# Two-layer context/latent trunk: gated delta scan, latent attention and gated FFN

A Trainium2 kernel in Tile, and a series of changes to it. Each change is traced through the code, then its result is given.

The kernel traces generators for a 256-token context and a 512-token latent stream over two layers; `weave` interleaves them by rank and by cost clocks for TensorE and VectorE, and names in `done` hold a generator back. `gdn_pre` stages the delta-rule operands in 1,024-column `g4` tiles, `gdn_scan` consumes them, and attention and `ffn` follow. Weights stream through small raw rings and are split into high and low F32R halves, so that `gemm` uses three matmuls per block. Tile derives the semaphores from reads and writes, and the slots come from fixed counts in `BUFS`, `RAWS` and `PSB`. The order in which `weave` steps the generators is therefore the order in which tiles of one tag claim their slots.

## The inputs

The reference program's inputs, by name, type and shape:

~~~text
x: float32 [1, 512, 1024]
c: float32 [1, 1024]
ctx: float32 [1, 256, 1024]
c_ctx: float32 [1024]
w_mod: float32 [2, 1024, 6144]
b_mod: float32 [2, 6144]
norm1_g: float32 [2, 1024]
norm2_g: float32 [2, 1024]
w_in: float32 [2, 1024, 2496]
conv_w: float32 [2, 5, 1536]
a_log: float32 [2, 2, 8]
dt_bias: float32 [2, 2, 8]
gdn_norm_g: float32 [2, 64]
q_norm_g: float32 [2, 256]
w_uq: float32 [2, 256, 768]
kv_norm_g: float32 [2, 128]
w_ukv: float32 [2, 128, 1024]
w_out: float32 [2, 1024, 1024]
w_gate: float32 [2, 1024, 2816]
w_up: float32 [2, 1024, 2816]
w_down: float32 [2, 2816, 1024]
final_norm_g: float32 [1024]
~~~

## The kernel

This version passes the check below. Parts that the changes do not touch are left out, as marked.

~~~python
from contextlib import ExitStack
from functools import partial
from types import SimpleNamespace
import numpy as np
import concourse.bass as bass
import concourse.tile as tile
from concourse import mybir
from concourse._compat import with_exitstack
F32 = mybir.dt.float32
F32R = mybir.dt.float32r
I32 = mybir.dt.int32
AF = mybir.ActivationFunctionType
ALU = mybir.AluOpType
AX = mybir.AxisListType
PSUM = bass.MemoryType.PSUM
DRAM = bass.MemoryType.DRAM
P = 128
D = 1024
KD = 8
NC_ = 256
NL = 512
T = NC_ + NL
DEPTH = 2
HID = 2816
NH = 22
EPS = 1e-6
GRID_W = 64
GROUPS = ((0, 4), (4, 4), (8, 4), (12, 4), (16, 3), (19, 3))
SLOT = 776
C_ID, C_BLK1, C_TRIF, C_TRIB, C_SEL, C_MSK, C_ONE, C_BLKM, C_QB = 0, 128, 256, 384, 512, 520, 524, 525, 527
NCONST = 529
B_MOD, N1, N2, CW, AL, DT, GN, QN, KN, FN = 0, 48, 56, 64, 124, 132, 140, 141, 143, 144
NSMALL = 152
CTX = SimpleNamespace(n=NC_, nch=4, off=0, mi=1, h="m", t="tc", w="f")
LAT = SimpleNamespace(n=NL, nch=8, off=NC_, mi=0, h="hx", t="t", w="w")
BUFS = {"hx": 16, "m": 12, "g4": 16, "hd": 7, "t": 4, "ox": 7, "kc": 4, "tc": 3, "st": 1}
WIDTH = {"hx": 512, "m": 512, "g4": 1024, "hd": 512, "t": 516, "ox": 512, "kc": 256, "tc": 260, "st": 512}
RAWS = {"w": 2, "f": 3}
PSB = {"A": 2, "M": 1, "F": 1, "B": 2, "C": 2}
CHUNK_AT = {("tail", 0): 0, ("ckv", 0): 17, ("cq", 0): 18, ("cq", 1): 19}
CHUNK_AT.update({(m, j): 1 + 4 * j + i for j in range(4) for i, m in enumerate("kqvz")})
PACE = {("lat_chain", 1): 0.6, ("mla_prep", 1): 1.5}
class Stream:
    def __init__(self, gen, rank):
        self.gen, self.rank, self.t, self.wait = gen, rank, 0.0, None
def weave(streams):
    live = [Stream(g, r) for r, g in streams]
    clock = [0.0, 0.0]
    now = 0.0
    while live:
        ready = []
        for s in live:
            if s.wait is not None and s.wait():
                s.wait = None
                s.t = max(s.t, now)
            if s.wait is None:
                ready.append(s)
        s = min(ready, key=lambda r: (max(r.t, clock[0]), r.rank, r.t))
        r = next(s.gen, None)
        if r is None:
            live.remove(s)
        elif callable(r):
            s.wait = r
        else:
            end = s.t + r[0]
            for i, c in enumerate(r[1:]):
                clock[i] = max(clock[i], s.t) + c
                end = max(end, clock[i])
            s.t = end
            now = max(now, s.t)
@with_exitstack
def trunk_kernel(ctx, tc, xin, cc, wmod, small, win, wuq, wuk, wuv, wout, wgu, wdn, cst, rope, out):
    nc = tc.nc
    V, A, G, PE = nc.vector, nc.scalar, nc.gpsimd, nc.tensor
    def pool(name, bufs=1, space=None):
        kw = {} if space is None else {"space": space}
        return ctx.enter_context(tc.tile_pool(name=name, bufs=bufs, **kw))
# ... lines 78 to 83 left out
    uid = [0]
    def nm(s):
        uid[0] += 1
        return f"{s}_{uid[0]}"
    def slot(tag, dt=F32, w=None):
        width = WIDTH[tag]
        t = sp.tile([P, width], dt, name=nm(tag), tag=tag, bufs=BUFS[tag])
        return t[:, 0:w or width]
    def ps(tag):
        return pp.tile([P, 512], F32, name=nm("ps" + tag), tag=tag, bufs=PSB[tag])
    def sm(shape, tag, dt=F32, bufs=1):
        return mp.tile(shape, dt, name=nm(tag), tag=tag, bufs=bufs)
    def tt(out, a, b, op=ALU.mult, e=None):
        (e or V).tensor_tensor(out=out, in0=a, in1=b, op=op)
    def ts(out, a, s1, s2=None, op0=ALU.mult, op1=ALU.add, e=None):
        if s2 is None:
            (e or V).tensor_scalar(out=out, in0=a, scalar1=s1, scalar2=None, op0=op0)
        else:
            (e or V).tensor_scalar(out=out, in0=a, scalar1=s1, scalar2=s2, op0=op0, op1=op1)
    def stt(out, a, s, b, op0, op1):
        V.scalar_tensor_tensor(out=out, in0=a, scalar=s, in1=b, op0=op0, op1=op1)
    def act(out, a, f, **kw):
        A.activation(out, a, f, **kw)
    def cpy(out, a):
        act(out, a, AF.Copy)
    MUL, ADD, SUB = ALU.mult, ALU.add, ALU.subtract
    cct = cp.tile([P, KD, 2], F32, name="cct")
    nc.sync.dma_start(out=cct, in_=cc)
    cst_t = cp.tile([P, NCONST], F32, name="cst")
# ... lines 113 to 125 left out
    ident_r = cp.tile([P, P], F32R, name="ident_r")
    cpy(ident_r, ident)
    smalls, gh = [], []
    for l in range(DEPTH):
        t = cp.tile([P, NSMALL], F32, name=f"small{l}")
# ... lines 131 to 134 left out
    sc = cp.tile([P, KD, 32], F32, name="sc")
# ... lines 136 to 139 left out
    def raw_tile(ring):
        return wp.tile([P, 512], F32, name=nm(ring + "r"), tag=ring + "r", bufs=RAWS[ring])
    def load_w(src, n, ring):
# ... lines 143 to 147 left out
        for a in range(0, n, 512):
# ... lines 149 to 151 left out
            hi = wp.tile([P, 512], F32R, name=nm(ring + "h"), tag=ring + "h", bufs=2)[:, 0:m]
            lo = wp.tile([P, 512], F32R, name=nm(ring + "l"), tag=ring + "l", bufs=2)[:, 0:m]
# ... lines 154 to 156 left out
        return halves
    def split(src, hi, lo):
        cpy(hi, src)
        tt(lo, src, hi, SUB)
    def gemm(w, xs, o, a=0, n=None):
        nk = len(xs)
        cnt = 0
        for k in range(nk):
            hi, lo = w[k // 4]
            wk = slice((k % 4) * P, (k % 4) * P + P)
            for ww, xx in ((hi, xs[k][0]), (hi, xs[k][1]), (lo, xs[k][0])):
                PE.matmul(o, ww[:, wk], xx if n is None else xx[:, a:a + n], start=cnt == 0, stop=cnt == 3 * nk - 1)
                cnt += 1
    def gemm_f32(w, xs, o):
        for k, x_ in enumerate(xs):
            PE.matmul(o, w[:, k * P:k * P + P], x_, start=k == 0, stop=k == len(xs) - 1)
    def pipelined(items, load, use, depth=1):
        items = list(items)
        q = []
        for i in range(min(depth, len(items))):
            q.append(load(items[i]))
        for i, it in enumerate(items):
            if i + depth < len(items):
                q.append(load(items[i + depth]))
            yield use(it, q.pop(0))
    def pair(st, tag=None):
        if st is CTX:
            t = slot(tag or "m", F32R)
            return t[:, 0:NC_], t[:, NC_:]
        return slot(tag or "hx", F32R), slot(tag or "hx", F32R)
    def load_x(st, src):
        xs = []
        for i in range(0, KD, 2):
            t = slot("m" if st is CTX else "g4")
            v = t.rearrange("p (k t) -> p k t", k=2)
            nc.sync.dma_start(out=v, in_=src[i:i + 2].rearrange("k p t -> p k t"))
            xs += [v[:, 0, :], v[:, 1, :]]
        return xs
    def spill(xs, dst):
        for i, x_ in enumerate(xs):
            nc.gpsimd.dma_start(out=dst[i], in_=x_)
    class Mod:
        def __init__(self, l):
            self.l = l
            self.t = sm([P, 48, 2], "mod", bufs=2)
            self.al = sm([P, 2, KD, 2], "al", bufs=2)
            self.units = [(g, k) for g in range(3) for k in range(KD)]
            self.ps = None
        def load(self, g, k, tag):
            w = WIDTH[tag]
            parts = []
            for a in range(0, 2048, w):
                t = slot(tag)
                nc.sync.dma_start(out=t, in_=wmod[self.l, k * P:(k + 1) * P, 2048 * g + a:2048 * g + a + w])
                parts += [t[:, b:b + 512] for b in range(0, w, 512)]
            return parts
        def ticks(self, n, tag):
            todo = [self.units.pop(0) for _ in range(n)]
            parts = self.load(*todo[0], tag)
            for i, u in enumerate(todo):
                nxt = self.load(*todo[i + 1], tag) if i + 1 < n else None
                yield 2.5, 0, 0
                self.unit(*u, parts)
                parts = nxt
                yield 1, 0.92, 0.1
        def unit(self, g, k, parts):
# ... lines 223 to 237 left out
            b = smalls[l][:, B_MOD + 16 * g:B_MOD + 16 * g + 16].rearrange("p (j i) -> p i j", j=4)
            tt(o, pt[:, 0:32].rearrange("p (i j r) -> p i j r", i=4, j=4), b.unsqueeze(3).to_broadcast([P, 4, 4, 2]), ADD)
            for i, gg, scale, gain in ((0, 0, 8, N1), (1, 2, 32, N2)):
                if gg == g:
                    ts(self.al[:, i], self.t[:, scale:scale + 8, :], 1.0, op0=ADD)
                    tt(self.al[:, i], self.al[:, i], smalls[l][:, gain:gain + KD].unsqueeze(2).to_broadcast([P, KD, 2]))
    def rsqrt(q, n, tag):
        y, t = sm([P, n], tag + "y"), sm([P, n], tag + "t")
        ts(y.bitcast(I32), q.bitcast(I32), -0.5, 1597463007.0)
        ts(q, q, -0.5)
        for _ in range(3):
            tt(t, y, y)
            tt(t, t, q)
            stt(y, t, 1.5, y, ADD, MUL)
        return y
    def rms_rows(st, chunks, scale, tag):
        n = st.n
        nk = len(chunks)
        pc = ps(tag)[:, 0:n]
        acc = None
        for k, c in enumerate(chunks):
            sq = slot(st.t, w=n)
            act(sq, c, AF.Square)
            if k and k < nk - 1:
                tt(acc, acc, sq, ADD)
            else:
                acc = sq
            if k >= nk - 2:
                PE.matmul(pc, ones_k.to_broadcast([P, P]), acc, start=k == max(nk - 2, 0), stop=k == nk - 1)
        q, y, t = (slot(st.t, w=n) for _ in range(3))
        ts(q, pc, -0.5 * scale, -0.5 * EPS)
        act(y, q, AF.Ln, scale=-2.0)
        act(y, y, AF.Exp, scale=-0.5)
        act(t, y, AF.Square)
        tt(t, t, q)
        stt(y, t, 1.5, y, ADD, MUL)
        return y
    def modulated(st, xs, al, modt, shift, tag, native=False):
        pr = rms_rows(st, xs, 1.0, tag)
        i = st.mi
        hs = []
        if native:
            for k in range(0, KD, 2):
                t = slot("m")
                for o in (0, 1):
                    h = t[:, NC_ * o:NC_ * o + NC_]
                    stt(h, xs[k + o], al[:, k + o, i:i + 1], pr, MUL, MUL)
                    act(h, h, AF.Identity, bias=modt[:, shift + k + o, i:i + 1])
                    hs.append(h)
            return hs
        for k in range(KD):
            t = slot(st.t, w=st.n)
            hi, lo = pair(st)
            stt(t, xs[k], al[:, k, i:i + 1], pr, MUL, MUL)
            act(hi, t, AF.Identity, bias=modt[:, shift + k, i:i + 1])
            stt(lo, t, modt[:, shift + k, i:i + 1], hi, ADD, SUB)
            hs.append((hi, lo))
        return hs
    def gates(l, st, ab):
# ... lines 297 to 353 left out
        scr = dp.tile([2, u, 64], F32, name=nm("gscr"), tag=nm("gscr"))
        nc.gpsimd.dma_start(out=scr.rearrange("h u i -> u h i"), in_=gt.rearrange("u (h i) -> u h i", h=2))
        return dict(eg=eg, gl=gl, ekl=ekl, gcb=gcb, scr=scr)
    def silu2(dst, src, th):
        act(th, src, AF.Tanh, scale=0.5)
        stt(dst, th, 1.0, src, ADD, MUL)
    def conv(l, st, p, chunk, dst):
        n = st.n
        raw = slot(st.t, w=n + 4)
        G.memset(raw[:, 0:2], 0.0)
        G.memset(raw[:, n + 2:n + 4], 0.0)
        cpy(raw[:, 2:n + 2], p)
        cw = smalls[l][:, CW + 5 * chunk:CW + 5 * chunk + 5]
        ts(dst, raw[:, 0:n], cw[:, 0:1])
        for j in range(1, 5):
            stt(dst, raw[:, j:j + n], cw[:, j:j + 1], dst, MUL, ADD)
        silu2(dst, dst, raw[:, 0:n])
    def st_tile():
        return slot("st")
    def u3(t):
        return t.rearrange("p (c i) -> p c i", i=64)
    U = 16
    def gdn_pre(l, st, hjs, kf, qf, vf, gt, res):
        ekl, gcb, scr = gt["ekl"], gt["gcb"], gt["scr"]
        nch = st.nch
        def u0(d):
            return (4 * d + hjs[0]) * nch
        def col(t, d):
            return t[:, u0(d):u0(d) + U]
        full = qf is not None
        gb = [slot("g4") for _ in range(2)]
        kt = slot("g4")
        qg = [slot("g4") for _ in range(2)] if full else []
        qk = [slot("g4") for _ in range(2)] if full else []
        for t in [kt] + qg + qk:
            G.memset(t[:, 0:1], 0.0)
        for d in range(2):
            t = gb[d]
            for hp in range(2):
                src = scr[hp, u0(d):u0(d) + U, :].rearrange("u i -> (u i)")
                nc.gpsimd.dma_start(out=t[64 * hp:64 * hp + 64, :], in_=src.partition_broadcast(64))
        yield 4, 0, 0
        ssq = sm([P, U], "ssq")
        def turned(f, a):
            pt = ps("B")
            for c in range(8):
                for hp in range(2):
                    s = slice(64 * hp, 64 * hp + 64)
                    PE.matmul(pt[s, 64 * c:64 * c + 64], u3(f)[s, a + c, :], ident[s, s], start=True, stop=True)
            return pt
        for a in (0, 8):
            pt = turned(kf, a)
            cpy(kt[:, 64 * a:64 * a + 512], pt)
            sq = st_tile()
            act(sq, pt, AF.Square)
            V.reduce_sum(out=ssq[:, a:a + 8], in_=u3(sq), axis=AX.X)
            yield 2, 1, 0.7
        ts(ssq, ssq, 4 * EPS, op0=ADD)
        lw = sm([P, U], "lw")
        act(lw, ssq, AF.Ln)
        rr = sm([P, U], "rr")
        act(rr, lw, AF.Exp, scale=-0.5)
        t1 = sm([P, U], "rt1")
        tt(t1, rr, rr)
        tt(t1, t1, ssq)
        ts(t1, t1, -0.5, 1.5)
        tt(rr, rr, t1)
        sv = sm([P, U], "sv")
        stt(sv, rr, 0.5, ssq, MUL, MUL)
        rw = sm([P, U], "rw")
        tt(rw, rr, rr)
        yield 4, 0, 1.4
        for a in (0, 8):
            pt = turned(vf, a)
            tt(u3(vf)[:, a:a + 8, :], u3(pt), sv[:, a:a + 8].unsqueeze(2).to_broadcast([P, 8, 64]))
            yield 2, 1, 0.6
        vs = vf
        kws = []
        for d in range(2):
            if full:
                act(qg[d], gb[d], AF.Exp)
            for hp in range(2):
                s = slice(64 * hp, 64 * hp + 64)
                G.affine_select(out=u3(gb[d])[s], in_=u3(gb[d])[s], compare_op=ALU.is_ge, fill=-1e30, base=0,
                                pattern=[[0, U], [1 if d == 0 else -1, 64]], channel_multiplier=-1 if d == 0 else 1)
            dc = sm([P, U], "dc")
            tt(dc, col(gcb, d), lw, ADD)
            tt(u3(gb[d]), u3(gb[d]), dc.unsqueeze(2).to_broadcast([P, U, 64]), SUB)
            act(gb[d], gb[d], AF.Exp)
            kw = sm([P, U], "kw", bufs=4)
            tt(kw, col(ekl, d), rw)
            kws.append(kw)
            yield 4, 0, 1.6
        qe = None
        if full:
            qe = sm([P, U], "qe", bufs=2)
            sq = qk[0]
            act(sq, qf, AF.Square)
            pt = ps("B")
            for c in range(U // 2):
                PE.matmul(pt[:, 2 * c:2 * c + 2], sq[:, P * c:P * c + P], blk_q, start=True, stop=True)
            ts(qe, pt[:, 0:U], 1.0, 256 * EPS * EPS)
        nz = 1 if qf is None else 2
        nb = 8 // nz
        for b in range(0, U, nb):
            pt = ps("B")
            pv = pt.rearrange("p (c z i) -> p c z i", z=nz, i=64)
            for c in range(nb):
                for z, f in enumerate((kf, qf)[0:nz]):
                    for hp in range(2):
                        s = slice(64 * hp, 64 * hp + 64)
                        PE.matmul(pv[s, c, z, :], u3(kf)[s, b + c, :], u3(f)[s, b + c, :], start=True, stop=True)
            for d in range(2):
                if nz == 2:
                    tt(u3(qk[d])[:, b:b + nb], pv[:, :, 1, :], u3(gb[d])[:, b:b + nb])
                tt(u3(gb[d])[:, b:b + nb], pv[:, :, 0, :], u3(gb[d])[:, b:b + nb])
            yield 3, 1, 1.6
        if qf is not None:
            for d in range(2):
                tt(qg[d], qf, qg[d], e=G)
        bm = gb
        bd, L, M = (slot("g4") for _ in range(3))
        G.memset(bd[:, 0:1], 0.0)
        G.memset(L[:, 0:1], 0.0)
        G.memset(M, 0.0)
        G.memset(M[:, 0:1024:33], 1.0)
        b3 = bd.rearrange("p (u i) -> p u i", i=32)
        stt(b3[:, 0:U, :], u3(bm[0])[:, :, 32:64], m1, u3(bm[0])[:, :, 0:32], MUL, ADD)
        bt = st_tile()
        stt(bt.rearrange("p (u i) -> p u i", i=32), u3(bm[1])[:, :, 0:32], m0, u3(bm[1])[:, :, 32:64], MUL, ADD)
        V.transpose(out=bd[:, 512:1024], in_=bt)
        L3 = L.rearrange("p (i j) -> p i j", j=32)
        V.transpose(out=L3, in_=bd.rearrange("p (u i) -> p i u", i=32))
        M3 = M.rearrange("p (i j) -> p i j", j=32)
        tmp = slot("st", w=256)
        for r in range(31):
            n, m = 31 - r, r + 1
            t3 = tmp[:, 0:n * m].rearrange("p (a b) -> p a b", b=m)
            tt(t3, L3[:, r + 1:32, r:r + 1].to_broadcast([P, n, m]), M3[:, r:r + 1, 0:m].to_broadcast([P, n, m]))
            tt(M3[:, r + 1:32, 0:m], M3[:, r + 1:32, 0:m], t3, SUB)
            yield 1, 0, 0.5
# ... lines 495 to 511 left out
        for c in range(U):
            for hp in range(2):
                r0, r1 = 64 * hp, 64 * hp + 32
                PE.matmul(zv[r0:r0 + 32, c, :], z3[r1:r1 + 32, c, :], X1[r1:r1 + 32, c, :], start=True, stop=True, tile_position=(r1, r0))
                PE.matmul(zv[r1:r1 + 32, c, :], z3[r0:r0 + 32, c, :], X2[r0:r0 + 32, U + c, :], start=True, stop=True, tile_position=(r0, r1))
        vv = gb
        act(u3(vv[0])[:, :, 0:32], X1[:, 0:U, :], AF.Identity, scale=m0)
        act(u3(vv[0])[:, :, 32:64], X1[:, 0:U, :], AF.Identity, scale=m1)
        stt(u3(vv[0])[:, :, 32:64], zv, nm0, u3(vv[0])[:, :, 32:64], MUL, ADD)
        act(u3(vv[1])[:, :, 0:32], X2[:, U:2 * U, :], AF.Identity, scale=m0)
        act(u3(vv[1])[:, :, 32:64], X2[:, U:2 * U, :], AF.Identity, scale=m1)
        stt(u3(vv[1])[:, :, 0:32], zv, nm1, u3(vv[1])[:, :, 0:32], MUL, ADD)
        yield 6, 2, 2
        ke, W, ks = (bd, L), (M, vs), vv
        us = (kf, qf if full else slot("g4"))
        nh = len(hjs)
        for d in range(2):
            tt(u3(ke[d]), u3(kt), col(gt["eg"], d).unsqueeze(2).to_broadcast([P, U, 64]))
        for dst, lh, rh in ((us, vv, (vs, vs)), (W, ke, vv)):
            for a in range(0, U, 4):
                pt = ps("B")
                pv = pt.rearrange("p (n d i) -> p n d i", d=2, i=64)
                for q in range(4):
                    n, hi = divmod(a + q, nh)
                    for d in range(2):
                        c = hi * nch + (nch - 1 - n if d else n)
                        for hp in range(2):
                            s = slice(64 * hp, 64 * hp + 64)
                            PE.matmul(pv[s, q, d, :], u3(lh[d])[s, c, :], u3(rh[d])[s, c, :], start=True, stop=True)
                cpy(dst[a // 8][:, P * (a % 8):P * (a % 8) + 512], pt)
                yield 1.5, 0.6, 0.2
        for d in range(2):
            tt(u3(ks[d]), u3(kt), kws[d].unsqueeze(2).to_broadcast([P, U, 64]))
        res.update(us=us, W=W, ks=ks, qg=qg, qk=qk, qe=qe)
        yield 3, 0, 2.2
    carry = {}
    def gdn_scan(l, st, hjs, pre, gt, o_ts):
        gl = gt["gl"]
        us, W, ks, qg, qk, qe = (pre[n] for n in ("us", "W", "ks", "qg", "qk", "qe"))
        nch, nh = st.nch, len(hjs)
        bw = P * nh
        hs = [slice(64 * hp, 64 * hp + 64) for hp in range(2)]
        def block(ts_, n):
            w = bw * n
            return ts_[w // 1024][:, w % 1024:w % 1024 + bw]
        def v4(t):
            return t.rearrange("p (h d i) -> p h d i", d=2, i=64)
        if nh == 2:
            bank = ps("C")
            ws, kv = bank[:, 0:bw], bank[:, bw:]
# ... lines 562 to 564 left out
        def state(n):
            return v4(block(W, n - 1)) if n else S0
        def unit(hi, n, d):
            return hi * nch + (nch - 1 - n if d else n)
        def out_chunk(ob, hi, off, c):
            o = ob[:, off + 64 * c:off + 64 * c + 64]
            mm = []
            for d, n in ((0, c), (1, nch - 1 - c)):
                S = state(n)
# ... lines 574 to 581 left out
        for n in range(nch):
            last = n == nch - 1
            S = state(n)
# ... lines 585 to 639 left out
    mrs = [slice(96 - 64 * hp, 128 - 64 * hp) for hp in range(2)]
    def load_rope(rows=slice(0, P)):
        ct, st_ = slot("t"), slot("t")
        nc.sync.dma_start(out=ct[rows, 0:NL], in_=rope[rows, 0:NL])
        nc.sync.dma_start(out=st_[rows, 0:NL], in_=rope[rows, NL:])
        return ct[:, 0:NL], st_[:, 0:NL]
    def mla_norm(l, st, xs, scale, gn, tag):
        pr = rms_rows(st, xs, scale, tag)
        res = []
# ... lines 649 to 659 left out
    def keys(st, kr):
        n = st.n
        mk = (lambda: slot("kc", F32R)) if st is CTX else (lambda: slot("hx", F32R))
        K = [(mk(), mk()) for _ in range(2)]
# ... lines 664 to 680 left out
    def values(l, kvs, ring, ptag, blk):
        wv = load_w(wuv[l], 512, ring)[0]
        nt = sum(st.n // P for st, _ in kvs)
        per = WIDTH[blk] // 192
        tiles = []
        for i in range(-(-4 * nt // per)):
            t = slot(blk, w=192 * per)
            G.memset(t, 1.0)
            tiles.append(t.rearrange("p (b z e) -> p b z e", z=3, e=64))
        i = 0
        for st, kv in kvs:
            for a in range(0, st.n, P):
                pv = ps(ptag)
                for n, (x_, w) in enumerate(((kv[0], wv[0]), (kv[0], wv[1]), (kv[1], wv[0]))):
                    PE.matmul(pv, x_[:, a:a + P], w, start=n == 0, stop=n == 2)
                j = 0
                while j < 4:
                    b = (4 * i + j) % per
                    m = min(4 - j, per - b)
                    cpy(tiles[(4 * i + j) // per][:, b:b + m, 0:3:2, :], pv[:, P * j:P * j + P * m].rearrange("p (j z e) -> p j z e", j=m, z=2))
                    j += m
                i += 1
        return {(i, j): tiles[(4 * i + j) // per][:, (4 * i + j) % per] for i in range(nt) for j in range(4)}
# ... lines 704 to 722 left out
    def fill_rope(l, j, Q, qrh):
        for hp in range(2):
            h = 2 * j + hp
            for i in range(2):
                nc.gpsimd.dma_start(out=Q[hp][i][rrs[hp]], in_=qrh[i][32 * (h % 4):32 * (h % 4) + 32])
    def mla_ctx(l, cqh, kv, K, zero, yt):
        n = NC_
        Q = [pair(CTX) for _ in range(2)]
# ... lines 731 to 792 left out
    def qk_set(zero):
        kb = slot("g4", F32R).rearrange("p (h z t) -> p h z t", h=2, z=2)
        k1 = slot("g4", F32R).rearrange("p (z t) -> p z t", z=2)
        ks = [pair(LAT, "hd"), (k1[:, 0], k1[:, 1])]
        qs = [pair(LAT, "hd") for _ in range(2)]
        for hp in range(2):
            ts(qs[hp][1][mrs[hp]], zero, 0.0)
        kc = [(kb[:, hp, 0], kb[:, hp, 1]) for hp in range(2)]
        return dict(Q=qs, K=[kc, ks])
    def fill_keys(dst, src, zero):
        for hp in range(2):
            for i in range(2):
                V.tensor_copy(out=dst[hp][i][rrs[hp]], in_=src[hp][i][rrs[hp]])
                n = dst[hp][i].shape[1]
                ts(dst[hp][i][mrs[hp]], zero[:, 0:n], 0.0, 1.0 - i)
    def mla_lat(l, cqh, kvs, yt):
        n = NL
        qrh = [None]
        def prep(j, s, tag):
# ... lines 812 to 816 left out
            Q = s["Q"]
# ... lines 818 to 855 left out
        def attend(j, s, tag):
            y = raw_tile("f") if j < 3 else slot("hd")
            den = slot("t", w=n)
            for hp in range(2):
                Q = s["Q"][hp]
                nr, orr = nrs[hp], ors[hp]
                py = ps(tag)
                for i in range(6):
                    K = s["K"][0 if i < 2 else 1][hp]
# ... lines 865 to 877 left out
        return prep, attend
    def inproj(l, st, hs, todo, tag, on_use, ring):
        free = []
        def use(m, w):
            if not free:
                t = ps(tag)
                free.extend(t[:, a:a + st.n] for a in range(0, 512, st.n))
            p = free.pop(0)
            (gemm_f32 if ring == "g" else gemm)(w, hs, p)
            on_use(m, p)
            n = 0.01 * st.n
            return n, n, (0.96 if m[0] in 'kqv' else 0.4) * n
        return pipelined(todo, lambda m: load_w(win[l, CHUNK_AT[m]], 1024, ring), use, 2 if ring == "g" else 1)
    def outproj(l, st, ys, xs, modt, tag):
        def use(m, w):
            p = ps(tag[m % len(tag)])[:, 0:st.n]
            gemm(w, ys, p)
            stt(xs[m], p, modt[:, 16 + m, st.mi:st.mi + 1], xs[m], MUL, ADD)
            return 0.01 * st.n, 0.01 * st.n, 1.2 + 0.0012 * st.n
        return pipelined(range(KD), lambda m: load_w(wout[l, m], 1024, st.w), use)
    def ffn(l, st, xs, h2, modt, tags):
        n = st.n
        items = []
        for g, (f0, nf) in enumerate(GROUPS):
            items += [("gu", f0 + f, 0) for f in range(nf)]
            items += [("dn", m, g) for m in range(KD)]
        hid = []
        nh = [-1]
        turn = [0]
        def bank():
            turn[0] += 1
            return ps(tags[turn[0] % 2])
        def load(it):
            kind, m, g = it
            if kind == "gu":
                return load_w(wgu[l, m, 0], 1024, st.w), load_w(wgu[l, m, 1], 1024, st.w)
            f0, nf = GROUPS[g]
            return load_w(wdn[l, m][:, f0 * P:(f0 + nf) * P], nf * P, st.w)
        def use(it, w):
            kind, m, g = it
            if kind == "gu":
                if any(m == f0 for f0, _ in GROUPS):
                    hid.clear()
                if st is CTX:
                    b = bank()
                    pg, pu = b[:, 0:n], b[:, n:2 * n]
                else:
                    pg, pu = ps(tags[0]), ps(tags[1])
                gemm(w[0], h2, pg)
                gemm(w[1], h2, pu)
                t = slot(st.t, w=n)
                act(t, pg, AF.Tanh, scale=0.5)
                stt(t, t, 1.0, pg, ADD, MUL)
                stt(t, t, 0.5, pu, MUL, MUL)
                if st is CTX:
                    hi, lo = pair(st, "hd")
                else:
                    nh[0] += 1
                    hi, lo = pair(st, "hd" if nh[0] % 6 < 3 else "ox")
                split(t, hi, lo)
                hid.append((hi, lo))
                return 0.02 * n, 0.02 * n, 2.4 + 0.004 * n
            p = (bank() if st is CTX else ps(tags[0]))[:, 0:n]
            gemm(w, list(hid), p)
            stt(xs[m], p, modt[:, 40 + m, st.mi:st.mi + 1], xs[m], MUL, ADD)
            c = 0.01 * n * len(hid) / KD
            return c, c, 0.15 * len(hid) + 0.0012 * n
        return pipelined(items, load, use)
    class Mix:
        def __init__(self, l, st, hs, gset, full, ptag, ztag, otag, spilled=()):
            self.l, self.st, self.hs, self.gset, self.full, self.ptag = l, st, hs, gset, full, ptag
            self.tags = {"z": ztag, "o": otag}
            self.o, self.z, self.cq = {}, {}, []
            self.f = {g: {} for g in gset}
            self.pre = {g: {} for g in gset}
            self.tile, self.otiles = {}, []
            self.spilled = spilled
        def inproj(self, todo, ring=None):
            return inproj(self.l, self.st, self.hs, todo, self.ptag, self.use, ring or self.st.w)
        def part(self, kind, hj):
            n = self.st.n
            per = 512 // n
            if hj % per == 0:
                self.tile[kind] = slot(self.tags[kind])
                if kind == "o":
                    self.otiles.append(self.tile[kind])
            return self.tile[kind][:, n * (hj % per):n * (hj % per) + n]
        def use(self, m, p):
# ... lines 966 to 972 left out
            elif kind in "kqv":
# ... lines 974 to 977 left out
                if g in self.spilled:
                    if kind not in f:
                        f[kind] = dp.tile([len(g), P, st.n], F32, name=nm("fscr"), tag=nm("fscr"))
# ... lines 981 to 990 left out
            else:
# ... lines 992 to 995 left out
                else:
                    self.cq.append(t)
        def stage(self, g):
            f = self.f[g]
            if g in self.spilled:
                for kind in "kqv":
                    t = slot("g4")
                    nc.sync.dma_start(out=t.rearrange("p (j t) -> p j t", j=len(g)), in_=f[kind].rearrange("j p t -> p j t"))
                    f[kind] = t
            return gdn_pre(self.l, self.st, g, f["k"], f.get("q"), f["v"], self.gates, self.pre[g])
        def scan(self, g):
            o = None
            if self.full:
                for hj in g:
                    self.o[hj] = self.part("o", hj)
                o = [self.o[g[0]], self.o[g[1]]] if self.st is LAT else self.otiles
            return gdn_scan(self.l, self.st, g, self.pre[g], self.gates, o)
        def gate(self, hjs):
            for hj in hjs:
                tt(self.o[hj], self.o[hj], self.z[hj])
    def ysplit(st, ys):
        res = []
        for y in ys:
            hl = pair(st)
            split(y, *hl)
            res.append(hl)
        return res
    X01, X23, CALL = (0, 1), (2, 3), (0, 1, 2, 3)
    KQV = {g: [(m, hj) for hj in g for m in "kqv"] for g in (X01, X23, CALL)}
    ZS = [("z", hj) for hj in range(4)]
    CQS = [("ckv", 0), ("cq", 0), ("cq", 1)]
    done = set()
    def need(*names):
        return lambda: done.issuperset(names)
    def ctx_in():
        v.xc = load_x(CTX, xin[:, :, 0:NC_])
        v.mod = [Mod(0)]
        for _ in v.mod[0].ticks(8, "g4"):
            pass
        v.xx = load_x(LAT, xin[:, :, NC_:])
        yield 35, 0, 21.0
        hc = modulated(CTX, v.xc, v.mod[0].al[:, 0], v.mod[0].t, 0, "F", True)
        v.c = [Mix(0, CTX, hc, [CALL], True, "A", "hd", "hd")]
        yield 5, 0, 3.0
        yield from v.c[0].inproj([("tail", 0)] + KQV[CALL], "g")
        done.add("ckqv")
        yield from v.c[0].inproj(CQS + ZS, "g")
        done.add("cin")
    def ctx_chain(l):
        yield need("ckqv" if l == 0 else "c1kv")
        c = v.c[l]
        yield from c.stage(CALL)
        yield from c.scan(CALL)
        done.add(f"cscan{l}")
        if l == 0:
            yield need("cin")
            c.gate(CALL)
            done.add("cg")
    def ctx_mla():
        yield need("cin")
        c = v.c[0]
        v.kvc = [mla_norm(0, CTX, [c.ckv], 8.0, KN, "F")[0]]
        cqc = mla_norm(0, CTX, c.cq, 4.0, QN, "F")
        v.K = [keys(CTX, c.kr)]
        yield 6, 0, 3.6
        v.yc = []
        yield need("mod0")
        yield from mla_ctx(0, cqc, v.kvc[0], *v.K[0], v.yc)
        done.add("cmla")
    def ctx_ffn():
        yield need("cg", "cmla", "norm0")
        c, modt = v.c[0], v.mod[0].t
        ys = ysplit(CTX, [c.o[j] for j in range(4)] + v.yc)
        v.xc = load_x(CTX, xin[:, :, 0:NC_])
        yield 5, 0, 3.0
        yield from outproj(0, CTX, ys, v.xc, modt, "FM")
        h2 = modulated(CTX, v.xc, v.mod[0].al[:, 1], modt, 24, "F")
        yield 8, 0, 4.8
        yield from ffn(0, CTX, v.xc, h2, modt, ("F", "M"))
        v.cs = dp.tile([KD, P, NC_], F32, name=nm("cscr"), tag=nm("cscr"))
        spill(v.xc, v.cs)
        done.add("cffn")
    def ctx_in1():
        yield need("cffn", "att30")
        nmod = Mod(1)
        v.mod.append(nmod)
        yield from nmod.ticks(8, "m")
        done.add("head1")
        yield need("out0")
        v.xc = load_x(CTX, v.cs)
        hc = modulated(CTX, v.xc, nmod.al[:, 0], nmod.t, 0, "F")
        c = Mix(1, CTX, hc, [CALL], False, "F", None, None)
        v.c.append(c)
        yield 8, 0, 4.8
        yield from c.inproj([("tail", 0)] + [(m, hj) for hj in range(4) for m in "kv"])
        done.add("c1kv")
        yield from c.inproj([("ckv", 0)])
        v.kvc.append(mla_norm(1, CTX, [c.ckv], 8.0, KN, "F")[0])
        v.K.append(keys(CTX, c.kr))
        done.add("c1")
    def mod_rest(l):
        yield need("cin" if l == 0 else "start1")
        yield from v.mod[l].ticks(16, "m")
        done.add(f"mod{l}")
    def lat_in(l):
        yield need("ckqv" if l == 0 else "start1")
        hx = modulated(LAT, v.xx, v.mod[l].al[:, 0], v.mod[l].t, 0, "B")
        if l:
            v.xs = dp.tile([KD, P, NL], F32, name=nm("xscr"), tag=nm("xscr"))
            spill(v.xx, v.xs)
        yield 10, 0, 6.0
        x = Mix(l, LAT, hx, [X01, X23], True, "A", "ox", "ox", () if l else (X23,))
        v.x = x
        if l == 0:
            yield need("cin")
        yield from x.inproj([("tail", 0)] + KQV[X01])
        done.add(f"kqv01{l}")
        yield from x.inproj(KQV[X23] + ZS + CQS)
        done.add(f"lat{l}")
    def lat_chain(l):
        yield need(f"kqv01{l}", f"cscan{l}")
        x = v.x
        for g in (X01, X23):
            yield from x.stage(g)
            done.add(f"stage{g[0]}{l}")
            yield from x.scan(g)
            done.add(f"scan{g[0]}{l}")
            yield need(f"lat{l}")
            x.gate(g)
        done.add(f"gdn{l}")
    def mla_prep(l):
        yield need(f"lat{l}", f"cscan{l}", "cmla")
        x = v.x
        kvx = mla_norm(l, LAT, [x.ckv], 8.0, KN, "A")[0]
        cqx = mla_norm(l, LAT, x.cq, 4.0, QN, "A")
        done.add(f"norm{l}")
        Kx, zx = keys(LAT, x.kr)
        Kc, zc = v.K[l]
        sA = dict(Q=[pair(LAT) for _ in range(2)], K=[Kc, Kx])
        for hp in range(2):
            ts(sA["Q"][hp][1][mrs[hp]], zx, 0.0)
        v.yx = []
        prep, v.attend = mla_lat(l, cqx, [v.kvc[l], kvx], v.yx)
        v.sets = [sA]
        yield 6, 0, 3.6
        yield from prep(0, sA, "A")
        done.add(f"prep0{l}")
        if l:
            yield need("mod1")
        else:
            yield need(f"scan0{l}", "cffn")
        v.vt = values(l, [(CTX, v.kvc[l]), (LAT, kvx)], "w", "A", "m")
        done.add(f"vt{l}")
        yield 6, 0, 3.6
        if l:
            yield need("stage01")
        sB = qk_set(zx)
        v.sets.append(sB)
        fill_keys(sB["K"][0], Kc, zx)
        fill_keys(sB["K"][1], Kx, zx)
        for j in range(1, 4):
            if j > 1:
                yield need(f"att{j - 2}{l}")
            yield from prep(j, v.sets[j % 2], "A")
            done.add(f"prep{j}{l}")
    def mla_att(l):
        for j in range(4):
            yield need(f"vt{l}", f"prep{j}{l}")
            yield from v.attend(j, v.sets[j % 2], "A")
            done.add(f"att{j}{l}")
    def lat_ffn(l):
        yield need(f"gdn{l}", f"att3{l}", f"mod{l}")
        x, modt = v.x, v.mod[l].t
        ys = ysplit(LAT, [x.o[j] for j in range(4)] + v.yx)
        v.xx = load_x(LAT, v.xs if l else xin[:, :, NC_:])
        yield 3, 0, 1.8
        yield from outproj(l, LAT, ys, v.xx, modt, "A")
        h2 = modulated(LAT, v.xx, v.mod[l].al[:, 1], modt, 24, "A")
        done.add(f"out{l}")
        yield 8, 0, 4.8
        if l == 0:
            yield need("head1")
        yield from ffn(l, LAT, v.xx, h2, modt, ("A", "M"))
        if l == 0:
            yield need("c1", "cscan1")
            done.add("start1")
    def paced(gen, l):
        f = PACE.get((gen.__name__, l), 1)
        for r in gen(l):
            yield r if callable(r) else tuple(f * a for a in r)
    streams = [(1, ctx_in()), (1, ctx_mla()), (3, ctx_ffn()), (3, ctx_in1())]
    for l in range(DEPTH):
        streams += [(0, ctx_chain(l)), (1, mod_rest(l)), (2, lat_in(l)), (0, paced(lat_chain, l)),
                    (4, paced(mla_prep, l)), (5, mla_att(l)), (6, lat_ffn(l))]
    weave(streams)
    xx = v.xx
    pr = rms_rows(LAT, xx, 1.0, "A")
    for k in range(KD):
        t = slot("t", w=NL)
        stt(t, xx[k], smalls[0][:, FN + k:FN + k + 1], pr, MUL, MUL)
        nc.sync.dma_start(out=out[k], in_=t)
def _columns():
# ... lines 1198 to 1223 left out
def _constants():
# ... lines 1225 to 1253 left out
    rope = np.concatenate([np.tile(np.cos(ang).T.astype(f), (4, 1)), np.tile(np.sin(ang).T * sign[:, None], (4, 1))], axis=1)
    return c, rope
def _tiles(w, n):
    w = np.asarray(w)
    l, k = w.shape[0], w.shape[1]
    return np.ascontiguousarray(w.reshape(l, k // P, P, n, P).transpose(0, 3, 2, 1, 4).reshape(l, n, P, k))
def _layout(i):
    i = {k: np.asarray(v) for k, v in i.items()}
    cols, uq, uk, uv = _columns()
    o = {}
    xt = np.concatenate([i["ctx"][0].T, i["x"][0].T], axis=1)
    o["xin"] = xt.reshape(KD, P, T)
    o["cc"] = np.stack([i["c"][0].reshape(KD, P).T, i["c_ctx"].reshape(KD, P).T], axis=2)
    o["wmod"] = i["w_mod"]
    win = np.concatenate([i["w_in"], np.zeros((DEPTH, D, 1), np.float32)], axis=2)[:, :, cols]
    o["win"] = _tiles(win, 20)
    o["wuq"] = _tiles(i["w_uq"][:, :, uq], 8)
    o["wuk"] = _tiles(i["w_ukv"][:, :, uk], 4)
    o["wuv"] = i["w_ukv"][:, :, uv]
    o["wout"] = _tiles(i["w_out"], KD)
    o["wgu"] = np.stack([_tiles(i["w_gate"], NH), _tiles(i["w_up"], NH)], axis=2)
    o["wdn"] = _tiles(i["w_down"], KD)
    def col(a, n):
        return a.reshape(DEPTH, n, P).transpose(0, 2, 1)
    def heads(a):
        a = a.reshape(DEPTH, 2, 4, 2).transpose(0, 3, 1, 2).reshape(DEPTH, 2, 1, 8)
        return np.broadcast_to(a, (DEPTH, 2, 64, 8)).reshape(DEPTH, P, 8)
    cw = i["conv_w"].reshape(DEPTH, 5, 12, P).transpose(0, 3, 2, 1).reshape(DEPTH, P, 60)
    fn = np.broadcast_to(i["final_norm_g"].reshape(KD, P).T, (DEPTH, P, KD))
    gn = np.concatenate([i["gdn_norm_g"], i["gdn_norm_g"]], axis=1)[:, :, None]
    o["small"] = np.concatenate(
        [col(i["b_mod"], 48), col(i["norm1_g"], KD), col(i["norm2_g"], KD), cw, heads(i["a_log"]), heads(i["dt_bias"]),
         gn, col(i["q_norm_g"], 2), col(i["kv_norm_g"], 1), fn], axis=2)
    o["cst"], o["rope"] = _constants()
    return {k: np.ascontiguousarray(v) for k, v in o.items()}
_INS = ["xin", "cc", "wmod", "small", "win", "wuq", "wuk", "wuv", "wout", "wgu", "wdn", "cst", "rope"]
def kernel(**inputs):
    import concourse.bacc as bacc
    from concourse.bass_utils import run_bass_kernel_spmd
    nc = bacc.Bacc("TRN2", target_bir_lowering=False, num_devices=1)
    arrays = _layout(inputs)
    args = [nc.dram_tensor(n, arrays[n].shape, mybir.dt.from_np(arrays[n].dtype), kind="ExternalInput").ap() for n in _INS]
    out = nc.dram_tensor("out_0", (KD, P, NL), F32, kind="ExternalOutput").ap()
    with tile.TileContext(nc) as tc:
        trunk_kernel(tc, *args, out)
    r = run_bass_kernel_spmd(nc, [{n: arrays[n] for n in _INS}], core_ids=[0])
    return np.ascontiguousarray(r.results[0]["out_0"].reshape(D, NL).T)[None]
~~~

## The check

Each version is built for the chip and then run in the instruction-level simulator with its race detector on. The run must end, and the outputs must be finite and agree with the reference within bounds. A version can fail by a data race (a PSUM bank conflict among them), a semaphore race, a deadlock, NaN or inf, wrong values, a read of memory that it has not written, or a refusal by the build. The simulator fills memory that was never written with NaN and refuses most reads of bytes that still belong to an earlier tile. Tile gives a tile its slot at its first write; tiles of one tag take their slots in the order in which the code first writes them, while other ready work may be reordered; a deadlock over slots is found when the kernel is built.

## Change 1, to the kernel above

This one passes the check and is taken as given; a later change starts from it.

~~~diff
--- before.py
+++ after.py
@@ -33,13 +33,13 @@
 NSMALL = 152
 CTX = SimpleNamespace(n=NC_, nch=4, off=0, mi=1, h="m", t="tc", w="f")
 LAT = SimpleNamespace(n=NL, nch=8, off=NC_, mi=0, h="hx", t="t", w="w")
-BUFS = {"hx": 16, "m": 12, "g4": 16, "hd": 7, "t": 4, "ox": 7, "kc": 4, "tc": 3, "st": 1}
+BUFS = {"hx": 16, "m": 12, "g4": 21, "hd": 7, "t": 4, "ox": 7, "kc": 4, "tc": 3, "st": 1}
 WIDTH = {"hx": 512, "m": 512, "g4": 1024, "hd": 512, "t": 516, "ox": 512, "kc": 256, "tc": 260, "st": 512}
-RAWS = {"w": 2, "f": 3}
+RAWS = {"w": 2, "f": 2}
 PSB = {"A": 2, "M": 1, "F": 1, "B": 2, "C": 2}
 CHUNK_AT = {("tail", 0): 0, ("ckv", 0): 17, ("cq", 0): 18, ("cq", 1): 19}
 CHUNK_AT.update({(m, j): 1 + 4 * j + i for j in range(4) for i, m in enumerate("kqvz")})
-PACE = {("lat_chain", 1): 0.6, ("mla_prep", 1): 1.5}
+PACE = {("lat_chain", 1): 0.6, ("lat_stage", 1): 0.6, ("mla_prep", 1): 1.5}
 class Stream:
     def __init__(self, gen, rank):
         self.gen, self.rank, self.t, self.wait = gen, rank, 0.0, None
@@ -383,15 +383,16 @@
         full = qf is not None
         gb = [slot("g4") for _ in range(2)]
         kt = slot("g4")
-        qg = [slot("g4") for _ in range(2)] if full else []
         qk = [slot("g4") for _ in range(2)] if full else []
-        for t in [kt] + qg + qk:
+        bd, L, M = (slot("g4") for _ in range(3))
+        for t in [kt] + qk + [bd, L, M]:
             G.memset(t[:, 0:1], 0.0)
-        for d in range(2):
-            t = gb[d]
+        def spread(t, d):
             for hp in range(2):
                 src = scr[hp, u0(d):u0(d) + U, :].rearrange("u i -> (u i)")
                 nc.gpsimd.dma_start(out=t[64 * hp:64 * hp + 64, :], in_=src.partition_broadcast(64))
+        for d in range(2):
+            spread(gb[d], d)
         yield 4, 0, 0
         ssq = sm([P, U], "ssq")
         def turned(f, a):
@@ -430,8 +431,6 @@
         vs = vf
         kws = []
         for d in range(2):
-            if full:
-                act(qg[d], gb[d], AF.Exp)
             for hp in range(2):
                 s = slice(64 * hp, 64 * hp + 64)
                 G.affine_select(out=u3(gb[d])[s], in_=u3(gb[d])[s], compare_op=ALU.is_ge, fill=-1e30, base=0,
@@ -468,13 +467,7 @@
                     tt(u3(qk[d])[:, b:b + nb], pv[:, :, 1, :], u3(gb[d])[:, b:b + nb])
                 tt(u3(gb[d])[:, b:b + nb], pv[:, :, 0, :], u3(gb[d])[:, b:b + nb])
             yield 3, 1, 1.6
-        if qf is not None:
-            for d in range(2):
-                tt(qg[d], qf, qg[d], e=G)
         bm = gb
-        bd, L, M = (slot("g4") for _ in range(3))
-        G.memset(bd[:, 0:1], 0.0)
-        G.memset(L[:, 0:1], 0.0)
         G.memset(M, 0.0)
         G.memset(M[:, 0:1024:33], 1.0)
         b3 = bd.rearrange("p (u i) -> p u i", i=32)
@@ -522,12 +515,12 @@
         act(u3(vv[1])[:, :, 32:64], X2[:, U:2 * U, :], AF.Identity, scale=m1)
         stt(u3(vv[1])[:, :, 0:32], zv, nm1, u3(vv[1])[:, :, 0:32], MUL, ADD)
         yield 6, 2, 2
-        ke, W, ks = (bd, L), (M, vs), vv
-        us = (kf, qf if full else slot("g4"))
+        ke, W, ks = (bd, L), (M, kf), vv
+        us = ke
         nh = len(hjs)
         for d in range(2):
             tt(u3(ke[d]), u3(kt), col(gt["eg"], d).unsqueeze(2).to_broadcast([P, U, 64]))
-        for dst, lh, rh in ((us, vv, (vs, vs)), (W, ke, vv)):
+        for dst, lh, rh in ((W, ke, vv), (us, vv, (vs, vs))):
             for a in range(0, U, 4):
                 pt = ps("B")
                 pv = pt.rearrange("p (n d i) -> p n d i", d=2, i=64)
@@ -540,8 +533,14 @@
                             PE.matmul(pv[s, q, d, :], u3(lh[d])[s, c, :], u3(rh[d])[s, c, :], start=True, stop=True)
                 cpy(dst[a // 8][:, P * (a % 8):P * (a % 8) + 512], pt)
                 yield 1.5, 0.6, 0.2
+        qg = (vs, kt) if full else []
         for d in range(2):
             tt(u3(ks[d]), u3(kt), kws[d].unsqueeze(2).to_broadcast([P, U, 64]))
+        if full:
+            for d in range(2):
+                spread(qg[d], d)
+                act(qg[d], qg[d], AF.Exp)
+                tt(qg[d], qf, qg[d], e=G)
         res.update(us=us, W=W, ks=ks, qg=qg, qk=qk, qe=qe)
         yield 3, 0, 2.2
     carry = {}
@@ -1045,6 +1044,7 @@
         yield need("ckqv" if l == 0 else "c1kv")
         c = v.c[l]
         yield from c.stage(CALL)
+        done.add("cstage")
         yield from c.scan(CALL)
         done.add(f"cscan{l}")
         if l == 0:
@@ -1109,19 +1109,23 @@
         if l == 0:
             yield need("cin")
         yield from x.inproj([("tail", 0)] + KQV[X01])
-        done.add(f"kqv01{l}")
-        yield from x.inproj(KQV[X23] + ZS + CQS)
+        done.add(f"kqv0{l}")
+        yield from x.inproj(KQV[X23])
+        done.add(f"kqv2{l}")
+        yield from x.inproj(ZS + CQS)
         done.add(f"lat{l}")
+    def lat_stage(l):
+        for g in (X01, X23):
+            yield need(f"kqv{g[0]}{l}", *(["cstage"] if l == 0 else []), *([f"scan0{l}"] if 0 else []))
+            yield from v.x.stage(g)
+            done.add(f"stage{g[0]}{l}")
     def lat_chain(l):
-        yield need(f"kqv01{l}", f"cscan{l}")
-        x = v.x
         for g in (X01, X23):
-            yield from x.stage(g)
-            done.add(f"stage{g[0]}{l}")
-            yield from x.scan(g)
+            yield need(f"stage{g[0]}{l}", f"cscan{l}")
+            yield from v.x.scan(g)
             done.add(f"scan{g[0]}{l}")
             yield need(f"lat{l}")
-            x.gate(g)
+            v.x.gate(g)
         done.add(f"gdn{l}")
     def mla_prep(l):
         yield need(f"lat{l}", f"cscan{l}", "cmla")
@@ -1185,7 +1189,7 @@
             yield r if callable(r) else tuple(f * a for a in r)
     streams = [(1, ctx_in()), (1, ctx_mla()), (3, ctx_ffn()), (3, ctx_in1())]
     for l in range(DEPTH):
-        streams += [(0, ctx_chain(l)), (1, mod_rest(l)), (2, lat_in(l)), (0, paced(lat_chain, l)),
+        streams += [(0, ctx_chain(l)), (1, mod_rest(l)), (2, lat_in(l)), (0, paced(lat_stage, l)), (0, paced(lat_chain, l)),
                     (4, paced(mla_prep, l)), (5, mla_att(l)), (6, lat_ffn(l))]
     weave(streams)
     xx = v.xx
@@ -1290,7 +1294,7 @@
 def kernel(**inputs):
     import concourse.bacc as bacc
     from concourse.bass_utils import run_bass_kernel_spmd
-    nc = bacc.Bacc("TRN2", target_bir_lowering=False, num_devices=1)
+    nc = bacc.Bacc("TRN2", target_bir_lowering=False, num_devices=1, dynamic_dma_scratch_size=2048)
     arrays = _layout(inputs)
     args = [nc.dram_tensor(n, arrays[n].shape, mybir.dt.from_np(arrays[n].dtype), kind="ExternalInput").ap() for n in _INS]
     out = nc.dram_tensor("out_0", (KD, P, NL), F32, kind="ExternalOutput").ap()
~~~

## Change 2, to the kernel above

This one passes the check and is taken as given; a later change starts from it.

~~~diff
--- before.py
+++ after.py
@@ -422,11 +422,20 @@
         stt(sv, rr, 0.5, ssq, MUL, MUL)
         rw = sm([P, U], "rw")
         tt(rw, rr, rr)
-        yield 4, 0, 1.4
-        for a in (0, 8):
-            pt = turned(vf, a)
-            tt(u3(vf)[:, a:a + 8, :], u3(pt), sv[:, a:a + 8].unsqueeze(2).to_broadcast([P, 8, 64]))
-            yield 2, 1, 0.6
+        yield 7, 1, 1
+        kv = ((kf, kt), (vf, vf))
+        for n, (f, o) in enumerate(kv):
+            for a in (0, 8):
+                pt = ps("B")
+                for c in range(8):
+                    for hp in range(2):
+                        s = slice(64 * hp, 64 * hp + 64)
+                        PE.matmul(pt[s, 64 * c:64 * c + 64], u3(f)[s, a + c, :], ident[s, s], start=True, stop=True)
+                if n == 0:
+                    cpy(o[:, 64 * a:64 * a + 512], pt)
+                else:
+                    tt(u3(o)[:, a:a + 8, :], u3(pt), sv[:, a:a + 8].unsqueeze(2).to_broadcast([P, 8, 64]))
+                yield 2, 1, 0.6
         vs = vf
         kws = []
         for d in range(2):
~~~

## Change 3, on top of change 2

~~~diff
--- before.py
+++ after.py
@@ -251,27 +251,30 @@
             stt(y, t, 1.5, y, ADD, MUL)
         return y
     def rms_rows(st, chunks, scale, tag):
-        n = st.n
-        nk = len(chunks)
-        pc = ps(tag)[:, 0:n]
+        n = st.n // P
+        pc = ps(tag)
+        q = sm([P, n], "rq")
         acc = None
         for k, c in enumerate(chunks):
-            sq = slot(st.t, w=n)
+            sq = slot(st.t, w=st.n)
             act(sq, c, AF.Square)
-            if k and k < nk - 1:
+            if k and k < len(chunks) - 1:
                 tt(acc, acc, sq, ADD)
             else:
                 acc = sq
-            if k >= nk - 2:
-                PE.matmul(pc, ones_k.to_broadcast([P, P]), acc, start=k == max(nk - 2, 0), stop=k == nk - 1)
-        q, y, t = (slot(st.t, w=n) for _ in range(3))
-        ts(q, pc, -0.5 * scale, -0.5 * EPS)
-        act(y, q, AF.Ln, scale=-2.0)
-        act(y, y, AF.Exp, scale=-0.5)
-        act(t, y, AF.Square)
-        tt(t, t, q)
-        stt(y, t, 1.5, y, ADD, MUL)
-        return y
+            if k >= len(chunks) - 2:
+                o = 8 * (k == len(chunks) - 1)
+                for i in range(n):
+                    PE.matmul(pc[:, o + i:o + i + 1], acc[:, P * i:P * i + P], ones_k, start=True, stop=True)
+                if k == max(len(chunks) - 2, 0):
+                    ts(q, pc[:, o:o + n], scale, EPS)
+                else:
+                    stt(q, pc[:, o:o + n], scale, q, MUL, ADD)
+        r = rsqrt(q, n, "rn")
+        pr = ps(tag)
+        for i in range(n):
+            PE.matmul(pr[:, P * i:P * i + P], r[:, i:i + 1].to_broadcast([P, P]), ident, start=True, stop=True)
+        return pr[:, 0:st.n]
     def modulated(st, xs, al, modt, shift, tag, native=False):
         pr = rms_rows(st, xs, 1.0, tag)
         i = st.mi
@@ -393,22 +396,15 @@
                 src = scr[hp, u0(d):u0(d) + U, :].rearrange("u i -> (u i)")
                 nc.gpsimd.dma_start(out=t[64 * hp:64 * hp + 64, :], in_=src.partition_broadcast(64))
         yield 4, 0, 0
+        sq = kt
+        act(sq, kf, AF.Square)
+        pt = ps("B")
+        for c in range(U):
+            for hp in range(2):
+                s = slice(64 * hp, 64 * hp + 64)
+                PE.matmul(pt[s, c:c + 1], u3(sq)[s, c, :], blk_one[s, 64 * hp:64 * hp + 1], start=True, stop=True)
         ssq = sm([P, U], "ssq")
-        def turned(f, a):
-            pt = ps("B")
-            for c in range(8):
-                for hp in range(2):
-                    s = slice(64 * hp, 64 * hp + 64)
-                    PE.matmul(pt[s, 64 * c:64 * c + 64], u3(f)[s, a + c, :], ident[s, s], start=True, stop=True)
-            return pt
-        for a in (0, 8):
-            pt = turned(kf, a)
-            cpy(kt[:, 64 * a:64 * a + 512], pt)
-            sq = st_tile()
-            act(sq, pt, AF.Square)
-            V.reduce_sum(out=ssq[:, a:a + 8], in_=u3(sq), axis=AX.X)
-            yield 2, 1, 0.7
-        ts(ssq, ssq, 4 * EPS, op0=ADD)
+        ts(ssq, pt[:, 0:U], 4 * EPS, op0=ADD)
         lw = sm([P, U], "lw")
         act(lw, ssq, AF.Ln)
         rr = sm([P, U], "rr")
@@ -942,7 +938,11 @@
                     hi, lo = pair(st, "hd")
                 else:
                     nh[0] += 1
-                    hi, lo = pair(st, "hd" if nh[0] % 6 < 3 else "ox")
+                    if l == 0 and nh[0] % 6 < 3:
+                        t4 = slot("g4", F32R)
+                        hi, lo = t4[:, 0:n], t4[:, n:]
+                    else:
+                        hi, lo = pair(st, "hd" if nh[0] % 6 < 3 else "ox")
                 split(t, hi, lo)
                 hid.append((hi, lo))
                 return 0.02 * n, 0.02 * n, 2.4 + 0.004 * n
@@ -1074,7 +1074,11 @@
     def ctx_ffn():
         yield need("cg", "cmla", "norm0")
         c, modt = v.c[0], v.mod[0].t
-        ys = ysplit(CTX, [c.o[j] for j in range(4)] + v.yc)
+        scr = dp.tile([KD, P, NC_], F32, name=nm("yscr"), tag=nm("yscr"))
+        spill([c.o[j] for j in range(4)] + v.yc, scr)
+        done.add("cspill")
+        yield need("out0")
+        ys = ysplit(CTX, load_x(CTX, scr))
         v.xc = load_x(CTX, xin[:, :, 0:NC_])
         yield 5, 0, 3.0
         yield from outproj(0, CTX, ys, v.xc, modt, "FM")
@@ -1085,7 +1089,7 @@
         spill(v.xc, v.cs)
         done.add("cffn")
     def ctx_in1():
-        yield need("cffn", "att30")
+        yield need("cffn")
         nmod = Mod(1)
         v.mod.append(nmod)
         yield from nmod.ticks(8, "m")
@@ -1152,7 +1156,7 @@
         if l:
             yield need("mod1")
         else:
-            yield need(f"scan0{l}", "cffn")
+            yield need(f"scan0{l}", "cspill")
         v.vt = values(l, [(CTX, v.kvc[l]), (LAT, kvx)], "w", "A", "m")
         done.add(f"vt{l}")
         yield 6, 0, 3.6
@@ -1182,11 +1186,9 @@
         h2 = modulated(LAT, v.xx, v.mod[l].al[:, 1], modt, 24, "A")
         done.add(f"out{l}")
         yield 8, 0, 4.8
+        yield from ffn(l, LAT, v.xx, h2, modt, ("A", "M" if l else "B"))
         if l == 0:
-            yield need("head1")
-        yield from ffn(l, LAT, v.xx, h2, modt, ("A", "M"))
-        if l == 0:
-            yield need("c1", "cscan1")
+            yield need("c1", "cscan1", "head1")
             done.add("start1")
     def paced(gen, l):
         f = PACE.get((gen.__name__, l), 1)
~~~

The change rewrites `rms_rows` to return its row in PSUM, takes `ssq` from matmuls over squares kept in `kt`, and spills the context outputs so that `ctx_ffn` runs after `out0`. Two things are to be checked: whether `pr` keeps its bank until its last reader without blocking its own tag, and whether `ctx_ffn` and `lat_ffn` obtain slots and `done` names without a circular wait.

`rms_rows` asks its tag for two tiles. The last reader of `pc` writes `q` in SBUF, `rsqrt` works on `q`, and its result, with `ident`, feeds the matmuls into `pr`. With the single `F` slot, `pc` leaves before `pr` comes. `pr` has at most 512 fp32 columns, one bank. In `modulated` its readers are `stt` instructions whose other tensor `xs[k]` is in SBUF, and the Trainium skill's PSUM page allows VectorE one PSUM tensor input. That loop takes no bank, and neither does the kernel's last loop; the readers in `mla_norm` are among the lines left out.

`norm0` leads to `cspill`, then `vt0`, the attention and `out0`; only then come `cffn`, `head1` and `c1`, for which nothing before `out0` waits.

After `out0` the context `ffn` uses `hd`, `tc`, `F`, `M` and ring `f`; the latent one uses `g4`, `ox`, `t`, `A`, `B` and ring `w`. A context group needs 4 of 7 `hd`, a latent group at most 3 `g4` and 6 of 7 `ox`. The latent `xx` (4) and the layer-1 context staging (k, v, `gb` twice, `kt`, `bd`, `L`, `M`, `us[1]`: 9) leave 3 of 16 `g4`, which suffices.

Verdict: it passes the check.

Result: the version passed the check.

## Change 4, on top of change 1

~~~diff
--- before.py
+++ after.py
@@ -384,8 +384,7 @@
         gb = [slot("g4") for _ in range(2)]
         kt = slot("g4")
         qk = [slot("g4") for _ in range(2)] if full else []
-        bd, L, M = (slot("g4") for _ in range(3))
-        for t in [kt] + qk + [bd, L, M]:
+        for t in [kt] + qk:
             G.memset(t[:, 0:1], 0.0)
         def spread(t, d):
             for hp in range(2):
@@ -468,6 +467,9 @@
                 tt(u3(gb[d])[:, b:b + nb], pv[:, :, 0, :], u3(gb[d])[:, b:b + nb])
             yield 3, 1, 1.6
         bm = gb
+        bd, L, M = (slot("g4") for _ in range(3))
+        G.memset(bd[:, 0:1], 0.0)
+        G.memset(L[:, 0:1], 0.0)
         G.memset(M, 0.0)
         G.memset(M[:, 0:1024:33], 1.0)
         b3 = bd.rearrange("p (u i) -> p u i", i=32)
@@ -515,12 +517,12 @@
         act(u3(vv[1])[:, :, 32:64], X2[:, U:2 * U, :], AF.Identity, scale=m1)
         stt(u3(vv[1])[:, :, 0:32], zv, nm1, u3(vv[1])[:, :, 0:32], MUL, ADD)
         yield 6, 2, 2
-        ke, W, ks = (bd, L), (M, kf), vv
-        us = ke
+        us = (kf, M)
+        ke, W, ks = (bd, L), (slot("g4"), vs), vv
         nh = len(hjs)
         for d in range(2):
             tt(u3(ke[d]), u3(kt), col(gt["eg"], d).unsqueeze(2).to_broadcast([P, U, 64]))
-        for dst, lh, rh in ((W, ke, vv), (us, vv, (vs, vs))):
+        for dst, lh, rh in ((us, vv, (vs, vs)), (W, ke, vv)):
             for a in range(0, U, 4):
                 pt = ps("B")
                 pv = pt.rearrange("p (n d i) -> p n d i", d=2, i=64)
@@ -1044,7 +1046,6 @@
         yield need("ckqv" if l == 0 else "c1kv")
         c = v.c[l]
         yield from c.stage(CALL)
-        done.add("cstage")
         yield from c.scan(CALL)
         done.add(f"cscan{l}")
         if l == 0:
@@ -1116,7 +1117,7 @@
         done.add(f"lat{l}")
     def lat_stage(l):
         for g in (X01, X23):
-            yield need(f"kqv{g[0]}{l}", *(["cstage"] if l == 0 else []), *([f"scan0{l}"] if 0 else []))
+            yield need(f"kqv{g[0]}{l}")
             yield from v.x.stage(g)
             done.add(f"stage{g[0]}{l}")
     def lat_chain(l):
~~~

The change allocates `bd`, `L` and `M` later, places `us` in `kf` and `M` and `W` in a new `g4` tile and `vs`, and drops the `cstage` wait. Two things are to be checked: whether the tile behind `W[1]` keeps its products until `gdn_scan` has read them, and whether `lat_stage` gets its `g4` slots without a circular wait on the context scan.

`W` is `(slot("g4"), vs)`, so the later copies of its loop land in `vs`. Then `qg = (vs, kt)`, and `spread(qg[0], 0)` writes `scr` over `vs`. `gdn_scan` reads `block(W, n - 1)`; with `nh` = 2, `bw` is 256 and blocks 4 and up lie in `W[1]`. Their products are lost, a fault in the values. It needs a run, and the slots already stop the build.

Up to its `M` a staging holds 11 `g4` tiles: k, q, v, `gb` twice, `kt`, `qk` twice, `bd`, `L`, `M`. `W[0]` is a twelfth. `lat_stage(0)` now waits for `kqv00` alone. By the printed costs it starts inside the context's 31 solve yields at the same rank 0, and X01 reaches `M` after 12 yields, with the context still solving.

The context's 11 and X01's first 10 fill all 21 slots, so `G.memset(M, 0.0)` for X01 waits. X01's ten need its solve, which reads `M`. The context's eleven need its `W` and scan, and its `W[0]`, later in code order, cannot be first written ahead of that `M`. The circle is closed.

Verdict: it deadlocks.

Result: the version deadlocked.

~~~text
DeadlockException: Deadlock detected!
Tile gea_2607_14124 (needed by I-14125, InstActivation from kernel.py::106) is waiting for a slot of tag 'gea' of pool 'small' (bufs=1); all of that tag's slots are held by gea_1843_10061.
Tile g4_453_2326 (needed by I-2329, InstMemset from kernel.py::473) is waiting for a slot of tag 'g4' of pool 'slots' (bufs=21); all of that tag's slots are held by g4_100_590, g4_101_591, g4_102_592, g4_103_593, g4_244_1198, g4_254_1272, g4_256_1284, g4_257_1285, g4_258_1286, g4_272_1344, g4_325_1621, g4_326_1622, g4_327_1623, g4_328_1624, g4_329_1625, g4_451_2324, g4_452_2325, g4_64_325, g4_68_348, g4_71_370, g4_99_589.
Tile wh_1437_8629 (needed by I-8631, InstActivation from kernel.py::106) is waiting for a slot of tag 'wh' of pool 'weights' (bufs=2); all of that tag's slots are held by wh_1405_8531, wh_1434_8623.
[cut]
~~~

## Change 5, on top of change 3

~~~diff
--- before.py
+++ after.py
@@ -1186,9 +1186,11 @@
         h2 = modulated(LAT, v.xx, v.mod[l].al[:, 1], modt, 24, "A")
         done.add(f"out{l}")
         yield 8, 0, 4.8
-        yield from ffn(l, LAT, v.xx, h2, modt, ("A", "M" if l else "B"))
         if l == 0:
-            yield need("c1", "cscan1", "head1")
+            yield need("head1")
+        yield from ffn(l, LAT, v.xx, h2, modt, ("A", "M"))
+        if l == 0:
+            yield need("c1", "cscan1")
             done.add("start1")
     def paced(gen, l):
         f = PACE.get((gen.__name__, l), 1)
~~~

The change makes `lat_ffn(0)` wait for `head1` before its `ffn` instead of after it, and gives that `ffn` the PSUM tag `M` in place of `B`. Two things are to be checked: whether `head1` can be reached while `lat_ffn(0)` has not begun its `ffn`, and whether the single `M` bank is released by every other user before `ffn` needs it.

`done.add(f"out{l}")` stands before the new `yield need("head1")`. `out0` lets `ctx_ffn` pass its own `yield need("out0")`, run `outproj` and `ffn`, and add `cffn`. `ctx_in1` needs only `cffn`, runs `ticks(8, "m")` and adds `head1` before its next wait. The 12 `m` tiles of `values` have their last readers in the attention, which precedes `out0`; the context's tiles are freed by its own `ffn` and `spill`. So `head1` comes without one step of the latent `ffn`.

After `out0` the context takes `M` in `outproj(0, CTX, ys, v.xc, modt, "FM")` and in `ffn` with `("F", "M")`, all before `cffn`. The eight units of `g` = 0, whose `pt` is read by `tt(o, pt[:, 0:32]` and so on, end before `head1`. None of these readers needs the latent `ffn`, so the bank comes free for its first `pu`. Each `pu` is then let go by `stt(t, t, 0.5, pu, MUL, MUL)`.

`mod_rest(1)` waits for `start1`, added after this `ffn`. `c1` and `cscan1` come from `ctx_in1` and `ctx_chain(1)`, which do not wait for it.

Verdict: it passes the check.

Result: the version passed the check.
